# A change to a kernel

A Trainium2 kernel in raw Bass. Each change is traced through the code before it is run; then its result is given, and at the end why.

## The inputs

From the reference program:

~~~python
D_MODEL = 2048
BATCH = 1
SEQ = 256
DEPTH = 1
HEAD_DIM = 128
A_HEADS = 8
A_WIDTH = A_HEADS * HEAD_DIM
IDX_HEADS = 16
IDX_DIM = 64
TOPK_MAX = 256
B_HEADS = 4
B_WIDTH = B_HEADS * 2 * HEAD_DIM
Q_BLOCK = 128
ROPE_THETA = 10000.0
NORM_EPS = 1e-6
SUBLN_EPS = 1e-5
SPLIT_SIZES = (
    A_WIDTH, A_WIDTH, A_WIDTH, A_WIDTH,
    IDX_HEADS * IDX_DIM, IDX_DIM, IDX_HEADS,
    B_WIDTH, B_WIDTH, B_WIDTH, B_WIDTH,
    D_MODEL, D_MODEL,
)
IN_COLS = sum(SPLIT_SIZES)
kernel_name = 'hybrid_dsa_diffattn_gated_merge'
_drawn_inputs = setup_inputs
def setup_inputs(seed: int = 0) -> dict:
    key = jax.random.key(seed)
    ks = jax.random.split(key, 16)
    f32 = jnp.float32
    x = jax.random.normal(ks[0], (BATCH, SEQ, D_MODEL), f32)
    positions = jnp.broadcast_to(jnp.arange(SEQ, dtype=jnp.int32), (BATCH, SEQ))
    norm_gain = 1.0 + 0.02 * jax.random.normal(ks[1], (DEPTH, D_MODEL), f32)
    w_in = jax.random.normal(ks[2], (DEPTH, D_MODEL, IN_COLS), f32) * D_MODEL ** -0.5
    a_q_gain = 1.0 + 0.02 * jax.random.normal(ks[3], (DEPTH, HEAD_DIM), f32)
    a_k_gain = 1.0 + 0.02 * jax.random.normal(ks[4], (DEPTH, HEAD_DIM), f32)
    b_q_gain = 1.0 + 0.02 * jax.random.normal(ks[5], (DEPTH, HEAD_DIM), f32)
    b_k_gain = 1.0 + 0.02 * jax.random.normal(ks[6], (DEPTH, HEAD_DIM), f32)
    lambda_q1 = 0.1 * jax.random.normal(ks[7], (DEPTH, HEAD_DIM), f32)
    lambda_k1 = 0.1 * jax.random.normal(ks[8], (DEPTH, HEAD_DIM), f32)
    lambda_q2 = 0.1 * jax.random.normal(ks[9], (DEPTH, HEAD_DIM), f32)
    lambda_k2 = 0.1 * jax.random.normal(ks[10], (DEPTH, HEAD_DIM), f32)
    b_subln_gain = 1.0 + 0.02 * jax.random.normal(ks[11], (DEPTH, 2 * HEAD_DIM), f32)
    w_o_a = jax.random.normal(ks[12], (DEPTH, A_WIDTH, D_MODEL), f32) * A_WIDTH ** -0.5
    w_o_b = jax.random.normal(ks[13], (DEPTH, B_WIDTH, D_MODEL), f32) * B_WIDTH ** -0.5
    w_out = jax.random.normal(ks[14], (DEPTH, D_MODEL, D_MODEL), f32) * D_MODEL ** -0.5
    return {'x': x, 'positions': positions, 'norm_gain': norm_gain, 'w_in': w_in,
            'a_q_gain': a_q_gain, 'a_k_gain': a_k_gain, 'b_q_gain': b_q_gain, 'b_k_gain': b_k_gain,
            'lambda_q1': lambda_q1, 'lambda_k1': lambda_k1, 'lambda_q2': lambda_q2, 'lambda_k2': lambda_k2,
            'b_subln_gain': b_subln_gain, 'w_o_a': w_o_a, 'w_o_b': w_o_b, 'w_out': w_out}
def setup_inputs(seed=0):
    import zlib
    import numpy as np
    out = dict(_drawn_inputs(seed))
    spreads = {}
    factors = {'norm_gain': 4.18,
     'a_q_gain': 8.0,
     'a_k_gain': 8.0,
     'b_q_gain': 8.0,
     'b_k_gain': 8.0,
     'lambda_k1': 57.728,
     'lambda_q2': 7.039,
     'lambda_k2': 4.773,
     'b_subln_gain': 27.199,
     'lambda_q1': 8.0}
    for name, (base, spread) in spreads.items():
        noise = np.random.default_rng([zlib.crc32(name.encode()), seed]).standard_normal(out[name].shape)
        drawn = base * np.exp(spread * noise) if base else spread * noise
        out[name] = __import__('jax').numpy.asarray(drawn.astype(out[name].dtype))
    for name, factor in factors.items():
        out[name] = (out[name] * factor).astype(out[name].dtype)
    return out
~~~

## The kernel

This version passes the check below. Parts that the changes do not touch are left out, as marked.

~~~python
from contextlib import ExitStack
import concourse.bass as bass
from concourse import mybir
from concourse.alu_op_type import AluOpType as ALU
ACT = mybir.ActivationFunctionType
F32 = mybir.dt.float32
F32R = mybir.dt.float32r
I32 = mybir.dt.int32
P = 128
D = 2048
S = 256
LAST_PIECES = ((0, slice(0, 512)), (1, slice(0, 256)), (1, slice(256, 512)))
RT = S // P
KT = D // P
HD = 128
IDX_HEADS, IDX_DIM = 16, 64
TOPK = S // 4
A_HEADS, B_HEADS = 8, 4
NORM_EPS, SUBLN_EPS = 1e-6, 1e-5
LAMBDA_INIT = 0.2
SCALE = HD ** -0.5
IDX_SCALE = IDX_HEADS ** -0.5 * IDX_DIM ** -0.5
CW = 512
BLOCK = 32
# ... lines 25 to 31 stand in the diff
WARM_UP = 9
KIWI = IDX_DIM + IDX_HEADS
IDX_W = (384, 384, 256 + KIWI)
IDX_BLOCKS = tuple(w // P for w in IDX_W)
A_W = A_HEADS * HD
COL = {}
_at = 0
for _name, _width in (("qa", A_W), ("ka", A_W), ("va", A_W), ("ga", A_W), ("qi", A_W), ("kiwi", KIWI),
                      ("qb", A_W), ("kb", A_W), ("vb", A_W), ("gb", A_W), ("ma", D), ("mb", D)):
    COL[_name] = _at
    _at += _width
IN_COLS = _at
C_QK, C_V, C_G, C_M = 3, 11, 15, 19
# ... lines 45 to 50 left out
U_A = U_TOPK + CK
U_B = U_A + 4 * A_HEADS
# ... lines 53 to 63 left out
PACKED = 2
FIRST_UNITS = tuple((c, i) for i in range(CK) for c in range(PACKED))
FIRST_END = 2 * CK - 1
assert IDX_W[0] == IDX_W[1]
def chunk_end(c):
    return FIRST_END if isinstance(c, int) and c == 0 else c * CK + CK
# ... lines 70 to 77 stand in the diff
    at = (c - C_INDEX) % 2 * CK + i
    h = at - 1 if at <= 4 else at // 2 + 1 if at % 2 == 0 else None
    if at == 0 or h is None or h >= 8:
        return None
    return (c - C_INDEX) // 2 * 8 + h
def index_homes(c, h):
    h = h % 8
    wide = (chunk_bank(c + 1), chunk_bank(c + 1) + 1, 4, 5)[h // 4 * 2 + h % 2]
    return (6 + h % 2, h // 2 * P), (wide, h // 2 % 2 * S)
def chunk_bank(c):
    return 6 if c == PACKED else 2 * ((c + 1) % 2)
def build_layer(nc, x, x_columns, positions, w_in, a_q_gain, a_k_gain, b_q_gain, b_k_gain,
# ... lines 90 to 92 left out
    with ExitStack() as ctx:
        place = [-(-nc.sbuf_base // 64) * 64]
        def sb(name, shape, dt=F32, at=None):
            size = 4
            for n in shape[1:]:
                size *= n
            offset = place[0] if at is None else at
            if at is None:
                place[0] += -(-size // 64) * 64
                assert place[0] <= nc.sbuf_usable_end, (name, place[0])
            return nc.alloc_sbuf_tensor_at(name, shape, dt, offset=offset)
        def sem(name):
            return ctx.enter_context(nc.semaphore(name))
        raw = sb("raw", [P, RING, 2, CW])
        hi = sb("hi", [P, RING, 2, CW], F32R)
        lo = sb("lo", [P, RING, 2, CW], F32R)
        hT_hi = sb("hT_hi", [P, KT, S], F32R)
        hT_lo_flat = sb("hT_lo", [P, KT * LO_W + P // 2], F32R)
        hT_lo = hT_lo_flat[:, 0:KT * LO_W].rearrange("p (k n) -> p k n", n=LO_W)
        def lo_rows(k, r):
            return hT_lo[:, k, r * LO_STEP:r * LO_STEP + P]
        def packed_rows(k):
            return hT_lo[:, k, P // 2:P // 2 + P]
# ... lines 116 to 122 stand in the diff
        v_at = place[0]
        v = sb("v", [P, RT, 2 * A_W])
        v_r = sb("v_r", [P, RT, 2 * A_W], F32R, at=v_at)
        g_at = place[0]
        g = sb("g", [P, RT, 2 * A_W])
        g_r = sb("g_r", [P, RT, 2 * A_W], F32R, at=g_at)
        m_at = place[0]
        m = sb("m", [P, RT, 2 * D])
        m_r = sb("m_r", [P, RT, 2 * D], F32R, at=m_at)
        xt = sb("xt", [P, X_FRONT + KT * S], at=m_at)
        gainT, freq = xt[:, 0:KT], xt[:, KT:X_FRONT]
        K_LO, Q_LO, K_FIRST = slice(0, S), slice(S, S + P), slice(S + P, CW)
        K_LO_0, K_LO_1 = slice(0, P), slice(P, S)
        def of_map(t, part, home):
            return home[:, t % 2, t // 2 * CW + part.start:t // 2 * CW + part.stop]
        def of_four(n, part, home):
            maps = home[:, :, :].rearrange("p r (j s) -> p j r s", s=CW)
            first = {0: 0, 1: 0, 2: 4, 3: 4}[(n - C_QK) // 2] + 2 * ((n - C_QK) % 2)
            return maps[:, first:first + 2, :, part]
# ... lines 142 to 144 left out
        def x_tile(k):
            return xt[:, X_FRONT + k * S:X_FRONT + (k + 1) * S]
        vb_hi = qk_hi[:, 0:8, :].rearrange("p (r b) s -> p r (b s)", r=RT)
        vb_lo = v_r[:, :, A_W:2 * A_W]
        ident_r = sb("ident_r", [P, P], F32R)
        stage_at = place[0]
        stage = sb("stage", [P, RT, CW])
        stage_r = sb("stage_r", [P, RT, CW], F32R, at=stage_at)
        roped_at = place[0]
        roped = sb("roped", [P, RT, CW])
        roped_r = sb("roped_r", [P, RT, CW], F32R, at=roped_at)
        swapped_at = place[0]
        swapped = sb("swapped", [P, RT, CW])
        swapped_r = sb("swapped_r", [P, RT, CW], F32R, at=swapped_at)
        turned_home = nc.dram_tensor("turned", (P, RT * CW), F32, kind="Internal").ap()
        turned_rows = turned_home.rearrange("(q j) (c n) -> c j q n", j=BLOCK, c=P // BLOCK)
        def blocks_of(t):
            return t[:, :, :].rearrange("p r (b c i) -> p c (r b) i", c=P // BLOCK, i=BLOCK)
        landing = v[:, 0, A_W:2 * A_W]
        KEPT = 8 * 16
# ... lines 165 to 171 stand in the diff
        def by_three(t):
            return t.rearrange("p b (q i) -> p b q i", i=BLOCK)
        def columns_of(r):
            return landing.rearrange("p (q r a b i) -> p r a b q i", q=P // BLOCK, r=RT, a=2, i=BLOCK)[:, r]
        def merged_columns(r):
# ... lines 177 to 179 left out
        def four_blocks(first):
            return qkT[:, first:first + 4, :].rearrange("p b s -> p (b s)")
# ... lines 182 to 189 left out
        QB_COLS = 3 * P
# ... lines 191 to 196 left out
        probsT = [work_flat[2][:, i * QB_COLS:(i + 1) * QB_COLS] for i in range(2)]
# ... lines 198 to 216 left out
        ss_x, ms_x, rstd = small[:, 0:2], small[:, 2:4], small[:, 4:6]
        ss_h, ms_h, r_h = small[:, 8:16], small[:, 16:24], small[:, 24:32]
        lam_s, lam_e, neg_lam = small[:, 32:34], small[:, 34:36], small[:, 36:37]
        max_s, neg_max, sum_p = small[:, 40:44], small[:, 44:48], small[:, 48:52]
        inv_p, mix = small[:, 52:56], small[:, 56:58]
# ... lines 222 to 237 left out
        tab_ci = g[:, 1, 0:128].rearrange("p (r d) -> p r d", r=RT)
        tab_si = g[:, 1, 128:256].rearrange("p (r d) -> p r d", r=RT)
        ps = ctx.enter_context(nc.psum_tensor("ps", [P, 8, CW], F32))
        T0, S0 = 4, 6
# ... lines 242 to 245 left out
        raw_landed = [sem(f"raw_landed_{i}") for i in range(RING)]
# ... lines 247 to 255 left out
        chunk_out, tail_out = sem("chunk_out"), sem("tail_out")
# ... lines 257 to 260 left out
        x_squares, rstd_ready = sem("x_squares"), sem("rstd_ready")
        h_squares, r_h_ready, rope_done = sem("h_squares"), sem("r_h_ready"), sem("rope_done")
        qk_turned, turned_kept, turned_back = sem("qk_turned"), sem("turned_kept"), sem("turned_back")
        qkT_ready, qk_lo_ready = sem("qkT_ready"), sem("qk_lo_ready")
        index_turns, indexT_ready, index_lo_ready = sem("index_turns"), sem("indexT_ready"), sem("index_lo_ready")
        index_kept, index_back = ([sem(f"index_{what}_{n}") for n in range(C_QK)] for what in ("kept", "back"))
        idx_scores, idx_relu, idx_added = sem("idx_scores"), sem("idx_relu"), sem("idx_added")
        scores, neg_max_ready, probs_ready = sem("scores"), sem("neg_max_ready"), sem("probs_ready")
        probsT_psum, probsT_ready, heads_psum, og_ready = (sem("probsT_psum"), sem("probsT_ready"),
                                                           sem("heads_psum"), sem("og_ready"))
# ... lines 271 to 281 left out
        def _(sp):
            def load_x(j):
                at = slice(X_FRONT + X_CUTS[j] * S, X_FRONT + X_CUTS[j + 1] * S)
                sp.dma_start(xt[:, at], x_columns[:, at]).then_inc(x_landed[j], 16)
            def load_x_own(part):
                r, at = part // 2, slice((part % 2) * (D // 2), (part % 2 + 1) * (D // 2))
                sp.dma_start(x_own[:, r, at], x_rows[:, r, at]).then_inc(x_own_landed[r], 16)
# ... lines 289 to 294 left out
            def load(slot, u, weights, k0, col, width=CW):
                if not isinstance(u, int) or u >= RING:
                    sp.wait_ge(lo_ready, u - (RING - 1))
                src = weights[0][k0 * P:(k0 + 2) * P, bass.ds(col, width)].rearrange("(k p) n -> p k n", p=P)
                sp.dma_start(raw[:, slot, :, 0:width], src).then_inc(raw_landed[slot], 16)
            def load_chunk(c, col, width=CW):
                for i in range(CK):
                    load(i % RING, c * CK + i, w_in, 2 * i, col, width)
# ... lines 303 to 310 left out
            for u in range(EARLY, 2 * CK):
# ... lines 312 to 314 left out
                load(u % RING, u, w_in, 2 * i, COL["qi"] + c * IDX_W[0], IDX_W[0])
                if u == EARLY + 1:
                    sp.dma_start(pos_i[:, :], positions).then_inc(phases_landed, 16)
                if (c, i) in X_OWN_AFTER:
                    load_x_own(X_OWN_AFTER.index((c, i)))
# ... lines 320 to 322 left out
            for c, col in ((2, COL["qi"] + IDX_W[0] + IDX_W[1]),):
                for i in range(CK):
                    load(i % RING, c * CK + i, w_in, 2 * i, col, IDX_W[c])
                    if (c, i) in X_OWN_AFTER:
# ... lines 327 to 335 stand in the diff
            with sp.Fori(0, 8) as n:
                load_chunk(n + C_M, n * CW + COL["ma"])
            def load_projections(n):
                for b, weights in enumerate((w_o_a, w_o_b)):
                    for i in range(4):
                        load(i, n * 8 + (U_O + 4 * b + i), weights, 2 * i, n * CW)
            load_projections(0)
            sp.wait_ge(split_lo, 16)
            sp.dma_start(g[:, :, :], x_rows).then_inc(res_landed, 16)
            with sp.Fori(1, 4) as n:
                load_projections(n)
            with sp.Fori(0, 4) as n:
                for i in range(CK):
                    load(i % RING, n * CK + (U_W + i), w_out, 2 * i, n * CW)
            for n in range(3):
                sp.wait_ge(tail_out, 8 + n + 1)
                sp.dma_start(out_rows[:, :, n * CW:(n + 1) * CW],
                             g[:, :, n * CW:(n + 1) * CW]).then_inc(out_landed, 16)
            for n, (r, cols) in enumerate(LAST_PIECES):
# ... lines 355 to 357 left out
                sp.wait_ge(tail_out, 11 + n + 1)
                sp.dma_start(out_rows[:, r, at], g[:, r, at]).then_inc(out_landed, 16)
            sp.wait_ge(out_landed, (3 + len(LAST_PIECES)) * 16)
        @block.gpsimd
        def _(pool):
# ... lines 363 to 376 left out
            def mark(ins):
                ins.then_inc(pool_wrote, 1)
                wrote[0] = wrote[0] + 1
            def settle():
                pool.wait_ge(pool_wrote, wrote[0])
# ... lines 382 to 394 left out
            settle()
            mark(ts(red1, turns, ROUND, None, ALU.subtract))
            settle()
            for source, part, left in ((ang, TWO_PI_1, red2), (red2, TWO_PI_2, red3), (red3, TWO_PI_3, red4)):
                mark(ts(turns, red1, -part, None, ALU.mult))
                settle()
                mark(tt(left, turns, source, ALU.add))
                settle()
            mark(ts(ang, red4, PI_BELOW, -PI_BELOW, ALU.min, ALU.max))
            settle()
            mark(ts(turns, ang, 0.0, None, ALU.max))
            mark(ts(red1, ang, 0.0, None, ALU.min))
            settle()
            tt(absr, turns, red1, ALU.subtract).then_inc(reduced, 1)
            pool.wait_ge(sin_ready, 2)
            mark(ts(nsin_t, sin_t, -1.0, None, ALU.mult))
            settle()
            rows = [[t[:, r * 64:(r + 1) * 64] for t in (cos_t, nsin_t, sin_t)] for r in range(RT)]
            for r, (c_r, *s_r) in enumerate(rows):
                for b in range(2):
                    half_b = slice(b * 32, b * 32 + 32)
                    nc.gpsimd.tensor_copy(tab_ci[:, r, half_b], c_r[:, 0:64:2]).then_inc(index_tables_ready, 1)
# ... lines 417 to 422 stand in the diff
                    tt(tab_c[:, :, r, half_b], gains[:, :, half_b],
                       c_r.unsqueeze(1).to_broadcast(half_shape), ALU.mult).then_inc(tables_ready, 1)
                    tt(tab_s[:, :, r, half_b], gains[:, :, other],
                       s_r[b].unsqueeze(1).to_broadcast(half_shape), ALU.mult).then_inc(tables_ready, 1)
            ts(sub_gain[:, :], sub_gain[:, :], 1.0 - LAMBDA_INIT, None, ALU.mult).then_inc(tables_ready, 1)
            pool.wait_ge(x_squares, RT)
            root(rstd, ms_x, ss_x, D, RT, NORM_EPS).then_inc(rstd_ready, 1)
            def keep_index(t):
                pool.wait_ge(index_turns, t + 1)
                pool.dma_start(index_home[t], index_turned[t]).then_inc(index_kept[t], 16)
            keep_index(0)
            keep_index(1)
# ... lines 435 to 443 stand in the diff
                        to = index_landing[t][c * BLOCK:(c + 1) * BLOCK, :]
# ... lines 445 to 450 stand in the diff
                    pool.wait_ge(lam_sums, 1)
                else:
                    pool.wait_ge(qk_lo_ready, n)
                for c in range(P // BLOCK):
                    to = landing[c * BLOCK:(c + 1) * BLOCK, :]
                    pool.dma_start(to.rearrange("j (q n) -> j q n", q=P // BLOCK), turned_rows[c]).then_inc(turned_back, 16)
# ... lines 457 to 465 left out
            for h in range(B_HEADS):
# ... lines 467 to 472 left out
                root(r_o, ms_o, ss_o, 2 * HD, RT, SUBLN_EPS).then_inc(r_o_ready, 1)
# ... lines 474 to 480 left out
            for n in range(3):
                pool.wait_ge(merged_turned, n + 1)
                pool.wait_ge(turned_back, 64 * n + 4 * KEPT)
# ... lines 484 to 487 left out
                for c in range(P // BLOCK):
                    to = roped[c * BLOCK:(c + 1) * BLOCK, :, :].rearrange("j r n -> j (r n)")
                    pool.dma_start(to.rearrange("j (q n) -> j q n", q=P // BLOCK), turned_rows[c]).then_inc(turned_back, 16)
        @block.tensor
        def _(pe):
# ... lines 493 to 527 left out
            def w_in_unit(c, i, bank, width=CW):
                if not isinstance(c, int) or c >= 2:
                    if i == 0 and not (isinstance(c, int) and c == PACKED):
                        pe.wait_ge(chunk_out, c - 1)
# ... lines 532 to 553 left out
            def index_scores(c):
                eight = INDEX_CHUNKS.index(c)
                if eight == 0:
                    pe.wait_ge(indexT_ready, C_QK)
                    pe.wait_ge(index_lo_ready, C_QK)
                else:
                    pe.wait_ge(idx_relu, 8)
                pe.wait_ge(chunk_out, c)
# ... lines 562 to 585 left out
            def weighted_values(pT, bank, col, width):
                o = ps[:, bank, :]
                mm(o[:, 0:width], pT[:, 0:P], v[:, 0, col:col + width], start=True, stop=True)
                mm(o[:, width:2 * width], pT[:, P:2 * P], v[:, 0, col:col + width], start=True, stop=False)
                mm(o[:, width:2 * width], pT[:, 2 * P:3 * P], v[:, 1, col:col + width],
                   start=False, stop=True).then_inc(heads_psum, 1)
            def split_values(hi_T, col):
# ... lines 593 to 600 left out
                ins.then_inc(heads_psum, 1)
            for c in range(C_V, C_O):
                for i in range(CK):
# ... lines 604 to 606 left out
                    if c - 1 in INDEX_CHUNKS and i == 0:
                        pe.wait_ge(idx_relu, 8 * INDEX_CHUNKS.index(c - 1) + 4)
                    if U_A <= u < U_B:
                        h, step = divmod(u - U_A, 4)
                        if step == 0:
                            if h < 2:
                                pe.wait_ge(idx_relu, IDX_HEADS)
                                pe.wait_ge(ident_ready, 1)
                                pe.wait_ge(qkT_ready, 8)
# ... lines 616 to 626 stand in the diff
                        h, step = divmod(u - U_B, 8)
                        if step == 0:
                            pe.wait_ge(og_ready, A_HEADS + h)
                            for n in range(2):
                                qk_scores(A_HEADS + 2 * h + n, QB + 2 * h + n, KB + 2 * h + n, S0 + n)
                        if step == 4:
                            pe.wait_ge(mixed, h + 1)
                            transpose_probs(probs_r[0], h)
                        if step == 5:
# ... lines 636 to 638 left out
                            split_values(pT_hi[h % 2], 2 * h * HD)
# ... lines 640 to 644 left out
            def projections(n):
                for branch in range(2):
                    for i in range(4):
                        first = isinstance(n, int)
                        if i == 0 and first:
                            pe.wait_ge(chunk_out, C_O - 1 + branch)
                            pe.wait_ge(split_lo, 8 + 4 * (branch + 1))
                        if i == 0 and not first:
                            pe.wait_ge(tail_out, n * 2 + (branch - 1))
# ... lines 654 to 699 left out
        def _(act):
# ... lines 701 to 721 left out
            def gated_hi(a, r):
                if a == 0 and r == 0:
                    act.wait_ge(heads_psum, A_HEADS + B_HEADS)
# ... lines 725 to 728 left out
            def make_hi(u, slot, turn, width=CW):
                act.wait_ge(raw_landed[slot], turn * 16 + 16)
                if not isinstance(u, int) or u >= RING:
                    act.wait_ge(unit_done, u - (RING - 1))
# ... lines 733 to 736 left out
            def chunk_to(c, dst, func=ACT.Copy, bank=None, width=CW):
# ... lines 738 to 741 left out
                for r in range(RT):
                    own = isinstance(c, int) and c < C_QK
                    ins = activation(dst(r), ps[:, bank + r, 0:width], func, scale=1.0 if own else rstd[:, r:r + 1])
                if isinstance(c, int) and c == C_QK - 1:
                    for r in range(RT):
                        ins = activation(kst[:, r, :], ps[:, bank + r, width:width + KIWI], func)
                ins.then_inc(chunk_out, 1)
            def index_chunk(n):
                if n > 0:
                    act.wait_ge(rope_done, n)
                width = IDX_BLOCKS[n] * P
                chunk_to(n, lambda r: stage[:, r, 0:width], width=width)
            def qk_chunk(n, bank):
                act.wait_ge(rope_done, n)
                chunk_to(n, lambda r: stage[:, r, :], bank=bank)
                act.wait_ge(chunk_out, n + 1)
                if n > C_QK:
                    act.wait_ge(turned_kept, 16 * (n - C_QK))
                for r in range(RT):
                    for h in range(4):
                        at = slice(h * HD, (h + 1) * HD)
                        j = 4 * r + h
                        ins = activation(swapped[:, r, at], stage[:, r, at], ACT.Square,
                                         accum_out=ss_h[:, j:j + 1])
                ins.then_inc(h_squares, 1)
            def qkT_out(n):
                act.wait_ge(turned_back, 64 * (n - C_QK) + 64)
                if (n - C_QK) // 2 % 2 == 0:
                    activation(by_blocks(of_blocks(n, slice(P, S), qk_hi)), columns_of(1), ACT.Copy)
                    activation(by_blocks(of_blocks(n, slice(0, P), qkT)), columns_of(0),
                               ACT.Copy).then_inc(qkT_ready, 1)
                else:
                    for r in range(RT):
                        activation(by_blocks(of_blocks(n, slice(r * P, (r + 1) * P), qk_hi)), columns_of(r), ACT.Copy)
                    activation(by_blocks(of_four(n, K_FIRST, m)), columns_of(0), ACT.Copy).then_inc(qkT_ready, 1)
            def index_T_out(n):
                act.wait_ge(index_back[n], 64)
                first, blocks = QI + sum(IDX_BLOCKS[:n]), IDX_BLOCKS[n]
                activation(by_three(qk_hi[:, first:first + blocks, P:S]), index_columns(n, 1)[:, 0:blocks], ACT.Copy)
                ins = activation(by_three(qkT[:, first:first + blocks, 0:P]), index_columns(n, 0)[:, 0:blocks], ACT.Copy)
# ... lines 782 to 794 left out
            for u in range(1, FIRST_END):
# ... lines 796 to 800 left out
                else:
                    make_hi(u, u % RING, u // RING, IDX_W[0])
            for c in range(1, C_QK + 2):
                for i in range(FIRST_END - RING - CK if c == 1 else 0, CK):
                    if (c, i) == (1, 4):
# ... lines 806 to 831 stand in the diff
                act.wait_ge(neg_max_ready, tile + 1)
                for t, at in enumerate((slice(0, P), slice(P, QB_COLS))):
                    j = 2 * n + t
                    ins = activation(probs[buf][:, at], masked[buf][:, at], ACT.Exp, scale=SCALE,
                                     bias=neg_max[:, j:j + 1], accum_out=sum_p[:, j:j + 1])
                ins.then_inc(probs_ready, 1)
            def probsT_out(head, buf):
                act.wait_ge(probsT_psum, head + 1)
                activation(probsT[buf] if head < A_HEADS else pT_hi[buf], ps[:, T0 + buf, 0:QB_COLS], ACT.Copy).then_inc(probsT_ready, 1)
            for c in range(C_V, C_O):
                for i in range(CK):
                    u = c * CK + i
                    if i == 0:
                        if c == C_V:
                            qk_chunk(c - 1, chunk_bank(c - 1))
                        elif c <= C_G:
                            at = (c - 1 - C_V) * CW
                            chunk_to(c - 1, lambda r: v[:, r, at:at + CW])
                        elif c <= C_M:
                            at = (c - 1 - C_G) * CW
# ... lines 852 to 868 left out
                    if c == U_TOPK // CK and i in (2, 4):
                        at = slice((i - 2) // 2 * CW, i // 2 * CW)
                        act.wait_ge(chunk_out, C_G)
                        activation(vb_hi[:, :, at], v[:, :, A_W:2 * A_W][:, :, at], ACT.Copy).then_inc(vb_hi_ready, 1)
                    if U_A <= u < U_B:
                        h, step = divmod(u - U_A, 4)
# ... lines 875 to 878 left out
                    if U_B <= u < U_OGT:
                        h, step = divmod(u - U_B, 8)
# ... lines 881 to 888 left out
                        if step == 5:
                            act.wait_ge(heads_psum, A_HEADS + h + 1)
# ... lines 891 to 894 left out
                    if u >= U_OGT and i % 2 == 0:
                        n = (u - U_OGT) // 2
                        gated_hi(n // 2, n % 2)
                        if n >= 1 and n <= 6:
                            act.wait_ge(chunk_out, C_M + n)
                            part = m[:, :, (n - 1) * CW:n * CW]
                            activation(part, part, ACT.Sigmoid).then_inc(gates_ready, 1)
                    make_hi_ahead(c, i)
            def merged_hi(n):
                act.wait_ge(turned_back, 64 * n + 4 * KEPT + 64)
# ... lines 905 to 923 left out
        def _(dve):
            tt, stt, ts = nc.vector.tensor_tensor, nc.vector.scalar_tensor_tensor, nc.vector.tensor_scalar
            wrote = [0]
            def mark(ins):
                ins.then_inc(dve_wrote, 1)
                wrote[0] = wrote[0] + 1
            def settle():
                dve.wait_ge(dve_wrote, wrote[0])
# ... lines 932 to 950 left out
            def rope_products(n, width, cos_of, sin_of, rows, cols=CW):
                heads, hw = cols // width, width // 2
                src, cos_out, sin_out = (t[:, :, 0:cols].rearrange("p r (h d) -> p r h d", d=width)
                                         for t in (stage, roped, swapped))
                if 0 in rows and 0 < n < C_QK:
                    dve.wait_ge(index_turns, n)
                if 0 in rows and n > C_QK:
                    dve.wait_ge(turned_kept, 16 * (n - C_QK))
                for r in rows:
                    c_tab = cos_of(r).unsqueeze(1).to_broadcast([P, heads, width])
                    mark(tt(cos_out[:, r], src[:, r], c_tab, ALU.mult))
                    for b in range(2):
                        half_b, other = slice(b * hw, (b + 1) * hw), slice((1 - b) * hw, (2 - b) * hw)
                        s_tab = sin_of(r)[:, half_b].unsqueeze(1).to_broadcast([P, heads, hw])
                        mark(tt(sin_out[:, r, :, half_b], src[:, r, :, other], s_tab, ALU.mult))
            def rope_sum(cols=CW):
                settle()
                tt(roped[:, :, 0:cols], roped[:, :, 0:cols], swapped[:, :, 0:cols], ALU.add).then_inc(rope_done, 1)
            def norm_rope(n, i_tab, step):
                if step == 0:
                    if isinstance(n, int) and n == C_QK:
                        dve.wait_ge(tables_ready, 4 * RT + 1)
                    dve.wait_ge(r_h_ready, n - (C_QK - 1))
                    src = stage[:, :, :].rearrange("p r (h d) -> p (r h) d", d=HD)
                    mark(tt(src, src, r_h.unsqueeze(2).to_broadcast([P, 8, HD]), ALU.mult))
                elif step == 1:
                    settle()
                    rope_products(n, HD, lambda r: tab_c[:, bass.ds(i_tab, 1), r, :].squeeze(1),
                                  lambda r: tab_s[:, bass.ds(i_tab, 1), r, :].squeeze(1), range(RT))
                else:
                    rope_sum()
            def index_rope(n, step):
                if step == 0:
                    dve.wait_ge(index_tables_ready, 4 * RT)
                    dve.wait_ge(chunk_out, n + 1)
                    if n < PACKED:
# ... lines 987 to 993 stand in the diff
            def turned_by_row_tile(n):
                return index_turned[n].rearrange("p (c r b i) -> p r c b i", c=P // BLOCK, r=RT, i=BLOCK)
            def index_turn(n):
                dve.wait_ge(rope_done, n + 1)
# ... lines 998 to 1004 left out
                else:
                    mark(ins)
            def index_key():
                dve.wait_ge(rstd_ready, 1)
                mark(stt(rstd_2, rstd, IDX_SCALE, rstd, ALU.mult, ALU.mult))
                for r in range(RT):
                    own = rstd[:, r:r + 1]
                    mark(stt(k_cos[:, r], kst[:, r, 0:IDX_DIM], own, tab_ci[:, r], ALU.mult, ALU.mult))
                    for b in range(2):
                        half_b, other = slice(b * 32, b * 32 + 32), slice(32 - b * 32, 64 - b * 32)
                        mark(stt(k_swap[:, r, half_b], kst[:, r, other], own, tab_si[:, r, half_b], ALU.mult, ALU.mult))
                settle()
                for r in range(RT):
                    mark(ts(w_idx[:, r, :], kst[:, r, IDX_DIM:KIWI], rstd_2[:, r:r + 1], None, ALU.mult))
                for b in range(2):
                    mark(tt(kr[:, :, b * IDX_DIM:(b + 1) * IDX_DIM], k_cos, k_swap, ALU.add))
                settle()
                for r in range(RT):
                    src = kr[:, r, :].rearrange("p (c i) -> p c i", i=BLOCK)
                    ins = nc.vector.transpose(turned_by_row_tile(C_QK - 1)[:, r, :, IDX_BLOCKS[-1]], src)
                ins.then_inc(index_turns, 1)
            def index_lo_out(n):
# ... lines 1027 to 1034 left out
                ins.then_inc(index_lo_ready, 1)
            def turn(n):
                dve.wait_ge(rope_done, n + 1)
# ... lines 1038 to 1045 left out
            ts(hT_hi[:, 0, :], x_tile(0), gainT[:, 0:1], None, ALU.mult).then_inc(x_hi_first, 1)
# ... lines 1047 to 1054 left out
            for u in range(1, FIRST_END):
                if FIRST_UNITS[u][0] == 0:
                    x_lo(FIRST_UNITS[u][1])
                make_lo(u, u % RING, IDX_W[0])
            for c in range(1, C_QK + 2):
                for i in range(FIRST_END - RING - CK if c == 1 else 0, CK):
                    if c == 4 and i == 4:
                        dve.wait_ge(consts_landed, 9 * 16)
                        mark(tt(lam_prod[:, 0], lams[:, 0], lams[:, 1], ALU.mult))
                        mark(tt(lam_prod[:, 1], lams[:, 2], lams[:, 3], ALU.mult))
# ... lines 1065 to 1079 stand in the diff
                for i in range(CK):
                    if 1 <= i <= 3:
# ... lines 1082 to 1090 stand in the diff
                dve.wait_ge(scores, tile + 1)
                for t, at in enumerate((slice(0, P), slice(P, QB_COLS))):
                    j = 2 * n + t
                    mark(nc.vector.tensor_tensor_reduce(
                        out=masked[buf][:, at], in0=ps[:, bank, at], in1=bias[:, at], scale=1.0, scalar=MARK,
                        op0=ALU.add, op1=ALU.max, accum_out=max_s[:, j:j + 1]))
                settle()
                ts(neg_max[:, 2 * n:2 * n + 2], max_s[:, 2 * n:2 * n + 2], -SCALE, None,
                   ALU.mult).then_inc(neg_max_ready, 1)
            def turn_gated(a):
                dve.wait_ge(og_ready, (8, 8, 10, 12)[a])
                for r in range(RT):
                    src = g[:, r, a * CW:(a + 1) * CW].rearrange("p (b c i) -> p c b i", c=P // BLOCK, i=BLOCK)
                    to = gated_turned[a].rearrange("p (c r n) -> p r c n", c=P // BLOCK, r=RT)[:, r]
                    ins = nc.vector.transpose(to.rearrange("p c (b i) -> p c b i", i=BLOCK), src)
                ins.then_inc(gated_turns, 1)
            def gated_lo(a, r):
# ... lines 1108 to 1113 stand in the diff
                for t, at in enumerate(tiles):
                    mark(nc.vector.max(top8[:, t], score[:, at]))
                settle()
                for t, at in enumerate(tiles):
                    mark(nc.vector.match_replace(score[:, at], top8[:, t], score[:, at], MARK))
            for c in range(C_V, C_O):
                for i in range(CK):
                    u = c * CK + i
                    if c == C_V and 1 <= i <= 3:
                        norm_rope(c - 1, 3, i - 1)
# ... lines 1124 to 1128 left out
                    if h is not None:
# ... lines 1130 to 1132 left out
                        settle()
                        for t, at in enumerate((slice(0, P), slice(P, QB_COLS))):
                            ins = stt(score[:, at], rel[h % 4][:, at], w_idx[:, t, h:h + 1],
                                      (bias_b if h == 0 else score)[:, at], ALU.mult, ALU.add)
                            if t == 0:
                                mark(ins)
# ... lines 1139 to 1142 left out
                    if u == U_A - 1:
                        settle()
                        mark(ts(bias_a[:, :], score[:, :], 0.5 * MARK, NEG, ALU.is_gt, ALU.mult))
                        settle()
                        mark(tt(bias_a[:, :], bias_a[:, :], bias_b[:, :], ALU.add))
                        settle()
                    if U_A <= u < U_B:
                        h, step = divmod(u - U_A, 4)
# ... lines 1151 to 1172 stand in the diff
                            dve.wait_ge(chunk_out, C_M)
                        part = g[:, r, A_W:2 * A_W].rearrange("p (h d) -> p h d", d=2 * HD)
                        mark(tt(part, part, sub_gain[:, :].unsqueeze(1).to_broadcast([P, B_HEADS, 2 * HD]), ALU.mult))
                    if U_B <= u < U_OGT:
                        h, step = divmod(u - U_B, 8)
                        if step == 0:
                            for n in range(2):
                                masked_max(n, S0 + n, bias_b, n, A_HEADS + 2 * h + n)
                        if step == 2:
                            dve.wait_ge(probs_ready, A_HEADS + 2 * h + 2)
                            mark(nc.vector.reciprocal(inv_p, sum_p))
                            if h == 0:
                                dve.wait_ge(lam_exps, 1)
                                mark(stt(neg_lam, lam_e[:, 1:2], -LAMBDA_INIT, lam_e[:, 0:1],
                                         ALU.add, ALU.subtract))
                            settle()
                            mark(stt(mix, sum_p[:, 0:2], neg_lam, inv_p[:, 2:4], ALU.mult, ALU.mult))
                            settle()
                            for t, at in enumerate((slice(0, P), slice(P, QB_COLS))):
                                ins = stt(probs[0][:, at], probs[1][:, at], mix[:, t:t + 1], probs[0][:, at],
                                          ALU.mult, ALU.add)
                            ins.then_inc(mixed, 1)
                        if step == 3:
                            dve.wait_ge(probsT_ready, A_HEADS + h + 1)
                            tt(pT_lo[:, :], ps[:, T0 + h % 2, 0:QB_COLS], pT_hi[h % 2].bitcast(F32),
                               ALU.subtract).then_inc(pT_lo_ready, 1)
                        if step == 6:
# ... lines 1200 to 1202 left out
                            for t in range(RT):
                                at = A_W + h * 2 * HD
                                part = g[:, t, at:at + 2 * HD]
                                ins = stt(part, ps[:, S0, t * 2 * HD:(t + 1) * 2 * HD], f_o[:, t:t + 1], part,
                                          ALU.mult, ALU.mult)
                            ins.then_inc(og_ready, 1)
# ... lines 1209 to 1214 left out
            def add_residual(u, n):
# ... lines 1216 to 1218 left out
                part = g[:, :, n * CW:(n + 1) * CW]
                bank = 2 * (n % 2)
                tt(part, ps[:, bank:bank + 2, :], part, ALU.add).then_inc(tail_out, 1)
            def gate_a(n):
                dve.wait_ge(unit_done, n * 8 + (U_O + 4))
                part = m[:, :, bass.ds(n * CW, CW)]
                tt(part, ps[:, 0:2, :], part, ALU.mult).then_inc(tail_out, 1)
            def gate_b_and_merge(n):
                dve.wait_ge(unit_done, n * 8 + (U_O + 8))
                a_part, b_part = (m[:, :, bass.ds(n * CW + b * D, CW)] for b in range(2))
                tt(b_part, ps[:, 2:4, :], b_part, ALU.mult).then_inc(tail_out, 1)
# ... lines 1230 to 1251 left out
            for n in range(8):
                for i in range(8):
# ... lines 1254 to 1262 left out
                    if n < 4 and i == 4:
                        if n == 0:
                            dve.wait_ge(gates_ready, 6)
                            dve.wait_ge(chunk_out, C_O)
# ... lines 1267 to 1271 left out
            for n, (r, cols) in enumerate(LAST_PIECES):
                if n == 1:
                    dve.wait_ge(unit_done, U_END - 1)
                    part = g[:, 1, 3 * CW:4 * CW]
                    tt(part, ps[:, 3, :], part, ALU.add).then_inc(rest_added, 1)
                    dve.wait_ge(rest_added, 1)
                dve.wait_ge(last_pieces, n + 1)
                part = g[:, r, 3 * CW + cols.start:3 * CW + cols.stop]
                tt(part, ps[:, 2 + r if n == 0 else S0 + n - 1, cols], part, ALU.add).then_inc(tail_out, 1)
# ... lines 1281 to 1304 left out
~~~

## The check

Each version is built for the chip and then run in the instruction-level simulator with its race detector on. The run must end, and the outputs must be finite and agree with the reference within bounds. A version can fail by a data race, a semaphore race, a deadlock, NaN or inf, wrong values, a read of memory that it has not written, or a refusal by the build. The simulator fills memory that was never written with NaN and refuses most reads of bytes that still belong to an earlier tile. The race detector takes semaphore waits and drains, with what follows from them, as order. Queue order serves between TensorE's matmuls and transposes, except in the row-tile case below; on another engine it does not order a compute instruction's write after an earlier compute instruction's read, whatever the distance. It also counts as data races, when nothing orders them, two engines on one PSUM bank and 32-partition quadrant, reads included; two matmuls from different row tiles of one tiling mode into one bank and quadrant; and two Pool instructions in which different Q7 cores both read or both write the same 16 partitions, the cores being counted from each operand's start partition. A wait on an engine's compute instruction covers its earlier compute instructions. Most reads of SBUF or PSUM bytes last written under another tensor's name are refused, padding included.

## Change 1, to the kernel above

~~~diff
--- before.py
+++ after.py
@@ -25,7 +25,7 @@
 X_CUTS = (0, 1, 2, 4, 6, 8, 10, 12, 14, 16)
 X_FRONT = KT + HD // 2
 EARLY = 3
-X_OWN_AFTER = ((2, 1), (2, 3), (2, 5), (2, 7))
+X_OWN_AFTER = ((2, 4), (3, 0), (3, 3), (3, 6))
 LO_STEP, LO_W = P + P // 2, P + P // 2 + P
 CK = 8
 RING = 4
@@ -70,8 +70,11 @@
 def chunk_width(c):
     return IDX_W[c] if c < C_QK else CW
 INDEX_CHUNKS = (C_INDEX, C_INDEX + 2)
-INDEX_OUT = ((1, 7), (2, 3), (3, 0))
-INDEX_ROPE = (2 * CK, 2 * CK + 4, 3 * CK + 1)
+INDEX_OUT = ((1, 7), (2, 4), (3, 3))
+INDEX_ROPE = (2 * CK, 3 * CK, 3 * CK + 4)
+X_SQUARES = ((3, 5), (4, 1))
+FIRST_LATER = 3
+LATE = {C_QK: 3, C_QK + 1: 1}
 def index_head(c, i):
     if not C_INDEX <= c < C_INDEX + 4:
         return None
@@ -116,7 +119,7 @@
         qk_at = place[0]
         qkT = sb("qkT", [P, 5 * 8, S])
         qk_hi = sb("qk_hi", [P, 5 * 8, S], F32R, at=qk_at)
-        x_own = sb("x_own", [P, RT, D], at=qk_at + 4 * 24 * S)
+        x_own = sb("x_own", [P, RT, D], at=qk_at)
         ogT_hi = sb("ogT_hi", [P, KT, S], F32R, at=qk_at)
         ogT_lo = sb("ogT_lo", [P, KT, S], F32R, at=qk_at + 4 * KT * S)
         QI, QA, KA, QB, KB = 0, 8, 16, 24, 32
@@ -165,7 +168,7 @@
         index_home = nc.dram_tensor("index", (C_QK, P, RT * 3 * P), F32, kind="Internal").ap()
         def three_blocks(first):
             return qkT[:, first:first + 3, :].rearrange("p b s -> p (b s)")
-        index_turned = [three_blocks(at) for at in (16, 19, 12)]
+        index_turned = [three_blocks(at) for at in (16, 19, 24)]
         index_landing = [three_blocks(at) for at in (32, 35, 27)]
         def index_columns(n, r):
             return index_landing[n].rearrange("p (q r b i) -> p r b q i", q=P // BLOCK, r=RT, i=BLOCK)[:, r]
@@ -327,9 +330,14 @@
                         load_x_own(X_OWN_AFTER.index((c, i)))
                     for to, row in rows[i:i + 1] if c == 2 and i < CK - 1 else rows[i:] if c == 2 else ():
                         sp.dma_start(to, row[0].partition_broadcast(P)).then_inc(consts_landed, 16)
-            with sp.Fori(0, 2) as branch:
-                with sp.Fori(0, 4) as n:
-                    load_chunk(C_QK + branch * 4 + n, branch * COL["qb"] + n * CW)
+            for i in range(CK):
+                load(i % RING, C_QK * CK + i, w_in, 2 * i, 0)
+                if (C_QK, i) in X_OWN_AFTER:
+                    load_x_own(X_OWN_AFTER.index((C_QK, i)))
+            with sp.Fori(1, 4) as n:
+                load_chunk(n + C_QK, n * CW)
+            with sp.Fori(0, 4) as n:
+                load_chunk(n + (C_QK + 4), n * CW + COL["qb"])
             for c, name in ((C_V, "va"), (C_V + 2, "vb"), (C_G, "ga"), (C_G + 2, "gb")):
                 with sp.Fori(0, 2) as n:
                     load_chunk(n + c, n * CW + COL[name])
@@ -417,6 +425,7 @@
                     nc.gpsimd.tensor_copy(tab_si[:, r, half_b], s_r[b][:, 0:64:2]).then_inc(index_tables_ready, 1)
             half_shape = [P, 4, HD // 2]
             pool.wait_ge(consts_landed, 9 * 16)
+            pool.wait_ge(rope_done, PACKED)
             for r, (c_r, *s_r) in enumerate(rows):
                 for b in range(2):
                     half_b, other = slice(b * 64, b * 64 + 64), slice(64 - b * 64, 128 - b * 64)
@@ -435,9 +444,10 @@
             for n in range(8):
                 pool.wait_ge(h_squares, n + 1)
                 root(r_h, ms_h, ss_h, HD, 8, NORM_EPS).then_inc(r_h_ready, 1)
-                if n == 1:
+                if n == 2:
                     keep_index(2)
-                for t in range(C_QK if n == 1 else 0):
+                if 1 <= n <= C_QK:
+                    t = n - 1
                     pool.wait_ge(index_kept[t], 16)
                     index_rows = index_home[t].rearrange("(q j) (c n) -> c j q n", j=BLOCK, c=P // BLOCK)
                     for c in range(P // BLOCK):
@@ -445,6 +455,8 @@
                         pool.dma_start(to.rearrange("j (q n) -> j q n", q=P // BLOCK), index_rows[c]
                                        ).then_inc(index_back[t], 16)
                 pool.wait_ge(qk_turned, n + 1)
+                if n > 0:
+                    pool.wait_ge(turned_back, 64 * n)
                 pool.dma_start(turned_home, swapped[:, :, :].rearrange("p r n -> p (r n)")).then_inc(turned_kept, 16)
                 pool.wait_ge(turned_kept, 16 * n + 16)
                 if n == 0:
@@ -616,11 +628,14 @@
                                 pe.wait_ge(qk_lo_ready, 8)
                             else:
                                 pe.wait_ge(og_ready, h - 1)
+                            if h > 0:
+                                pe.wait_ge(probsT_ready, h)
+                                weighted_values(probsT[(h - 1) % 2], S0 + (h - 1) % 2, (h - 1) * HD, HD)
                             qk_scores(h, QA + h, KA + h, S0 + h % 2)
                         if step == 2:
                             pe.wait_ge(probs_ready, h + 1)
                             transpose_probs(probs_r[h % 2], h)
-                        if step == 3:
+                        if step == 3 and h == A_HEADS - 1:
                             pe.wait_ge(probsT_ready, h + 1)
                             weighted_values(probsT[h % 2], S0 + h % 2, h * HD, HD)
                     if U_B <= u < U_OGT:
@@ -806,26 +821,24 @@
                         act.wait_ge(reduced, 1)
                         activation(sin_t, ang, ACT.Sin).then_inc(sin_ready, 1)
                         activation(cos_t, absr, ACT.Sin, scale=-1.0, bias=HALF_PI).then_inc(sin_ready, 1)
-                    if c == C_QK and i in (1, 4):
-                        r = i // 4
+                    if (c, i) in X_SQUARES:
+                        r = X_SQUARES.index((c, i))
                         act.wait_ge(x_own_landed[r], 2 * 16)
-                        act.wait_ge(x_squares, r)
-                        junk = qkT[:, 0:8, :].rearrange("p a b -> p (a b)")
-                        activation(junk, x_own[:, r, :], ACT.Square, accum_out=ss_x[:, r:r + 1]).then_inc(x_squares, 1)
+                        activation(x_own[:, r, :], x_own[:, r, :], ACT.Square,
+                                   accum_out=ss_x[:, r:r + 1]).then_inc(x_squares, 1)
                     if (c, i) in INDEX_OUT:
                         index_chunk(INDEX_OUT.index((c, i)))
-                    if (c, i) == (C_QK + 1, 0):
+                    if (c, i) == (C_QK + 1, FIRST_LATER):
                         act.wait_ge(rstd_ready, 1)
-                    if c > C_QK and i == 0:
                         qk_chunk(c - 1, chunk_bank(c - 1))
                     make_hi_ahead(c, i)
             for c in range(C_QK + 2, C_V):
                 for i in range(CK):
                     if i == 0:
                         qk_chunk(c - 1, chunk_bank(c - 1))
-                    if i == 2:
+                    if i == 2 + LATE.get(c - 2, 0):
                         qkT_out(c - 2)
-                    if c == C_QK + 3 and 3 <= i <= 5:
+                    if c == C_QK + 5 and 3 <= i <= 5:
                         index_T_out(i - 3)
                     make_hi_ahead(c, i)
             def exps(tile, buf, n):
@@ -987,7 +1000,8 @@
                         upper = stage[P // 2:P, 0, 0:IDX_BLOCKS[n] * P]
                         mark(tt(upper, upper, swapped[P // 2:P, 0, 0:IDX_BLOCKS[n] * P], ALU.add))
                         settle()
-                    rope_products(n, IDX_DIM, lambda r: tab_ci[:, r, :], lambda r: tab_si[:, r, :], range(RT),
+                if step < RT:
+                    rope_products(n, IDX_DIM, lambda r: tab_ci[:, r, :], lambda r: tab_si[:, r, :], (step,),
                                   IDX_BLOCKS[n] * P)
                 else:
                     rope_sum(IDX_BLOCKS[n] * P)
@@ -1065,15 +1079,13 @@
                         settle()
                         nc.vector.reduce_sum(lam_s, lam_prod, axis=mybir.AxisListType.X).then_inc(lam_sums, 1)
                     for n, at in enumerate(INDEX_ROPE):
-                        if c * CK + i - at in (0, 1):
+                        if c * CK + i - at in (0, 1, 2):
                             index_rope(n, c * CK + i - at)
-                        if c * CK + i - at == 2:
+                        if c * CK + i - at == 3:
                             index_turn(n)
-                    if (c, i) == (C_QK + 1, 6):
-                        index_key()
-                    if c == C_QK + 1 and 1 <= i <= 3:
-                        norm_rope(c - 1, 0, i - 1)
-                    if c == C_QK + 1 and i == 3:
+                    if c == C_QK + 1 and 1 <= i - FIRST_LATER <= 3:
+                        norm_rope(c - 1, 0, i - FIRST_LATER - 1)
+                    if c == C_QK + 1 and i == FIRST_LATER + 3:
                         turn(c - 1)
                     make_lo_ahead(c, i)
             for c in range(C_QK + 2, C_V):
@@ -1082,9 +1094,11 @@
                         norm_rope(c - 1, (c - 1 - C_QK) // 2, i - 1)
                     if i == 3:
                         turn(c - 1)
-                    if i == 4:
+                    if i == 4 + LATE.get(c - 2, 0):
                         qk_lo_out(c - 2)
-                    if c == C_QK + 3 and i >= 5:
+                    if (c, i) == (C_QK + 2, 5):
+                        index_key()
+                    if c == C_QK + 5 and i >= 5:
                         index_lo_out(i - 5)
                     make_lo_ahead(c, i)
             def masked_max(buf, bank, bias, n, tile):
@@ -1108,6 +1122,18 @@
                 dve.wait_ge(split_hi, 9 + 2 * a + r)
                 tt(k_tiles(ogT_lo, a, r), gated_columns(a, r), k_tiles(ogT_hi, a, r).bitcast(F32),
                    ALU.subtract).then_inc(split_lo, 1)
+            def gate_head(h):
+                n = h % 2
+                dve.wait_ge(probs_ready, h + 1)
+                mark(nc.vector.reciprocal(inv_p[:, 2 * n:2 * n + 2], sum_p[:, 2 * n:2 * n + 2]))
+                dve.wait_ge(heads_psum, h + 1)
+                dve.wait_ge(chunk_out, C_G + 2)
+                settle()
+                for t in range(RT):
+                    part = g[:, t, h * HD:(h + 1) * HD]
+                    ins = stt(part, ps[:, S0 + n, t * HD:(t + 1) * HD], inv_p[:, 2 * n + t:2 * n + t + 1],
+                              part, ALU.mult, ALU.mult)
+                ins.then_inc(og_ready, 1)
             def topk_round():
                 tiles = (slice(0, P), slice(P, QB_COLS))
                 settle()
@@ -1151,22 +1177,15 @@
                         n = h % 2
                         if step == 0:
                             masked_max(n, S0 + n, bias_a, n, h)
+                            if h > 0:
+                                gate_head(h - 1)
                         if step == 1 and h < 2:
                             at = slice(h * CW, (h + 1) * CW)
                             dve.wait_ge(vb_hi_ready, h + 1)
                             tt(vb_lo[:, :, at], v[:, :, A_W:2 * A_W][:, :, at], vb_hi[:, :, at].bitcast(F32),
                                ALU.subtract).then_inc(vb_lo_ready, 1)
-                        if step == 3:
-                            dve.wait_ge(probs_ready, h + 1)
-                            mark(nc.vector.reciprocal(inv_p[:, 2 * n:2 * n + 2], sum_p[:, 2 * n:2 * n + 2]))
-                            dve.wait_ge(heads_psum, h + 1)
-                            dve.wait_ge(chunk_out, C_G + 2)
-                            settle()
-                            for t in range(RT):
-                                part = g[:, t, h * HD:(h + 1) * HD]
-                                ins = stt(part, ps[:, S0 + n, t * HD:(t + 1) * HD], inv_p[:, 2 * n + t:2 * n + t + 1],
-                                          part, ALU.mult, ALU.mult)
-                            ins.then_inc(og_ready, 1)
+                        if step == 3 and h == A_HEADS - 1:
+                            gate_head(h)
                     if c == C_M and i in (1, 2):
                         r = i - 1
                         if r == 0:
~~~

### Trace

1. Hunks in order.
   - `X_OWN_AFTER`: the four `x_own` loads move later, three of them into chunk 3.
   - `INDEX_OUT`, `INDEX_ROPE`, `X_SQUARES`, `FIRST_LATER`, `LATE`: new step positions.
   - `x_own`: moves from blocks 24..39 to blocks 0..15 of the qk area.
   - `index_turned[2]`: moves from blocks 12..14 to 24..26. Landings stay at 32..34, 35..37 and 27..29.
   - sp: the chunk 3 load is unrolled, and the other loads are two loops.
   - pool: a `rope_done` wait before the tables, index trips spread over n = 1..3, `keep_index(2)` at n = 2, a `turned_back` wait before `turned_home` is rewritten.
   - PE: `weighted_values` for head h-1 runs at step 0 of head h.
   - act: squares in place, `qk_chunk(3)` at (4,3), `qkT_out` shifted by `LATE`, `index_T_out` from chunk 6 to chunk 8.
   - DVE: index rope by row, `index_key` at (5,5), `qk_lo_out` shifted, `index_lo_out` at chunk 8, `gate_head` factored out and delayed.

2. sp loads. `load(..., C_QK * CK + i, w_in, 2 * i, 0)` gives units 24..31 at column 0, which is `COL["qa"]`. `n + C_QK` for n = 1..3 gives chunks 4..6 at columns 512..1536. The second loop gives chunks 7..10 from `COL["qb"]`. The columns and units are those of the old nest. `x_own` part 0 follows unit 20, part 1 unit 24, part 2 unit 27 and part 3 unit 30.

3. Do the squares hang? Act at (4,1) is at unit 33 and needs the load issued after unit 30. That load waits `lo_ready` 27, which DVE supplies well before. Pool waits `x_squares` 2, and both come from act. The dropped `act.wait_ge(x_squares, r)` had guarded one junk area written twice. Each square now writes its own row r, so nothing is left to guard.

4. Does anything overwrite `x_own` too soon? `qkT_out(3)` writes the QA blocks from 8 on at (5,5). It waits `turned_back` 64, which pool issues after `pool.wait_ge(x_squares, RT)`. That chain covers the earlier squares. `index_T_out` writes blocks 0..7 later still. Closed.

5. Index rope positions. n = 0: rows at 16 and 17, sum at 18, turn at 19. `INDEX_OUT` (2,4) is step 20 and waits `rope_done` 1. n = 1: steps 24..27, and (3,3) is step 27, needing 2 from step 26. n = 2: steps 28..31, and act's `qk_chunk(3)` at (4,3) needs 3. No circle appears.

6. Pool index trips. `keep_index(2)` at n = 2 needs `index_turns` 3, given by `index_key` at (5,5). DVE reaches that after `norm_rope(4)`, which needs only pool n = 1. The landing of t = 2 is written at n = 3 after `index_kept[2]`. Blocks 16..21 are rewritten by `qkT_out(5)` onward, whose `turned_back` 192 comes after pool waited `index_kept[0]` and `[1]`. Closed.

7. Delayed heads. h = 1: PE waits `probsT_ready` 1, writes values of head 0 into bank 6 and scores 1 into bank 7. h = 2: `og_ready` 1 covers `gate_head(0)`, which read bank 6, before scores 2 enter it. h = 7: values 6 at step 0, values 7 at step 3, `gate_head(7)` at step 3. Branch B then waits `og_ready` 8. DVE's `masked_max(h)` goes first, and its scores follow the values of h-1 on PE, so `heads_psum` h is already on its way. `sum_p` columns are rewritten by exps(h+1) only after `neg_max_ready` h+2, which DVE issues after `gate_head(h-1)`. Sound.

8. Index landings now live longer. Who next writes blocks 27..29? The last readers are act's `index_T_out(2)` at (8,5) and DVE's `index_lo_out(2)` at (8,7). The next writer is `qkT_out(7)` at c = 9, i = 2, since `LATE` has no entry for 7. For n = 7, (7-3)//2 % 2 is 0, so it writes `of_blocks(7, ...)` in `qk_hi` columns P..S and `qkT` columns 0..P. With four blocks per chunk from QA = 8, chunk 7 owns QB blocks 24..27. Block 27 is the first block of `index_landing[2]`.

9. Does `index_lo_out` read the landing? Its body is left out. The unrounded row-tile 1 values that `index_T_out` rounds into `qk_hi` stand in `index_columns(n, 1)`, so a residue needs that source. The flat layout is (q r b i) with 192 elements per q. Block 27 therefore holds all of q = 0, including its r = 1 part at elements 96..191. Both halves of the block are overwritten by `qkT_out(7)`.

10. Is the act write at (9,2) ordered after the DVE read at (8,7)? Candidates, one at a time.
    - `turned_back` 320 comes from pool n = 4, which waited `qk_turned` 5 (turn(7) at (8,3)) and `qk_lo_ready` 4 (`qk_lo_out(6)` at (8,4)). Both precede (8,7) on DVE.
    - `qk_chunk(8)` at (9,0) waits `rope_done` 8, which is `norm_rope(7)` at (8,3), and `turned_kept` 80, from pool n = 4.
    - `make_hi_ahead`: FIRST_END is 15 and the loop starts at unit 11, so it makes unit u + 4. At (9,1) it makes 77 and waits `unit_done` 74, that is unit 73. DVE made that lo at step 69, (8,5). The raw load of 77 waits `lo_ready` 74, the same unit.
    
    The best chain thus reaches only (8,5), which covers `index_lo_out(0)`. Unit 75, whose lo follows `index_lo_out(2)`, is first waited for at the end of (9,3). `index_lo_ready` is waited for in `index_scores` on PE, and no printed act line waits for it.

11. Act's own read at (8,5) against its write at (9,2): `act.wait_ge(chunk_out, n + 1)` in `qk_chunk(8)` waits on a later act instruction, so that pair closes. The DVE pair does not. In the old text the same read stood at chunk 6, long before (9,2).

12. Forecast. The engines run independently and order only through semaphores, as the Trainium skill's architecture page states. Act's write of block 27 in `qkT_out(7)` and DVE's read in `index_lo_out(2)` have no chain between them, so the detector should report a data race. It rests on the unseen bodies of `of_blocks` and `index_lo_out`, which the layout nearly fixes. No deadlock or name fault was found ahead of it.

Verdict before the run: it fails with a data race (chance of passing: 20 in 100).

### Result

The version failed with a data race.

~~~text
RaceCondition: Single-core race (core 0)
WRITE(qk_hi_55) without proper synchronization with prior op READ(qkT_54) which is DVE instruction #192, but this WRITE is only synchronized with DVE instructions through #189.
Prior Instruction I-6275 : DVE TensorTensor wait:S[indexT_ready]>=3 out=[dt.float32r@g_r_62_set+3456:[[4096, 128], [1, 256]]] in=[dt.float32@qkT_54_set+7008:[[10240, 128], [32, 2], [192, 4], [1, 32]], dt.float32@qk_hi_55_set+1664:[[10240, 128], [256, 2], [1, 128]]] op=AluOpType.subtract 
Current Instruction I-5047 : ACT Activation wait:S[turned_back]>=320 out=[dt.float32r@qk_hi_55_set+6272:[[10240, 128], [256, 4], [1, 128]]] in=[dt.float32@v_59_set+1152:[[4096, 128], [32, 4], [256, 4], [1, 32]], 0, 1, 0] func=ActivationFunctionType.Copy 
~~~

## Trying a fix

Steps 8 to 11 found this. The write at `qk_hi` 6272 is block 24, columns 128 on, four blocks through 27, behind `turned_back` 320. DVE's read at `qkT` 7008 is block 27 plus 96. Act needs the third `index_lo_ready` before `qkT_out(7)`; a wait there keeps the new positions.

~~~diff
--- before.py
+++ after.py
@@ -837,4 +837,6 @@
                     if i == 0:
                         qk_chunk(c - 1, chunk_bank(c - 1))
+                    if (c, i) == (C_QK + 6, 2):
+                        act.wait_ge(index_lo_ready, C_QK)
                     if i == 2 + LATE.get(c - 2, 0):
                         qkT_out(c - 2)
~~~

The third `index_lo_ready` comes at DVE's (8,7) and covers all residue reads, so act's (9,2) writes follow them, as do later writes of blocks 28, 29 and 32 to 37. DVE gets there needing `indexT_ready` 3 from act's (8,5) and earlier units, so no circle appears. The count ends at 3. The delayed heads and left-out aliases of `kst` may still hide a second fault. Chance of passing: 80 in 100.

The patched version passed the check.

The pass confirms that the added wait orders DVE's landing reads before ACT's write and brings no deadlock; the patched version was not run on a chip. It cures the fault and keeps every moved position. It gives up an overlap: ACT at (9,2) can no longer run ahead of the third `index_lo_out`. The same wait could stand inside `qkT_out` for n = 7. No hunk was tested alone, so none is proven by itself.

## Why change 1 failed

The deciding rule, from the check and the Trainium skill's architecture page, is that engines order only through semaphores. In the passing kernel `index_lo_out(2)` stood at (6,7), and the chains behind ACT's write, which lead back to DVE's chunk 8, covered it. On a chip nothing else orders the pair either: a late DVE would subtract from overwritten index values (not run).

The trace in hindsight. Steps 8 to 10 decided it and hold: the shared block, and a best chain that ends at (8,5). Step 9's layout was inferred from `index_columns`, since the bodies of `index_lo_out` and `of_blocks` are left out; the addresses in the message settle both. Step 10's u + 4 also rested on `make_hi_ahead` and `make_lo_ahead`, which are left out. The trace named no second fault, and the patched version, with only the added wait, passed the check.

To carry over. When a change moves a read of a shared buffer later, find the next writer of those blocks on another engine and follow each wait it makes back to the exact step of the reading engine. A chain that ends two steps short of the moved read does not cover it.
